# A change to a kernel

A Trainium2 kernel in Tile. Each change is traced through the code before it is run; then its result is given, and at the end why.

## The inputs

From the reference program:

~~~python
D_MODEL = 1024
BATCH = 1
SEQ = 1024
DEPTH = 1
DEC_BATCH = 8
DEC_SEQ = 8
PAST_LEN = 4096
PAGE_SIZE = 128
N_HEADS = 8
N_KV_HEADS = 2
HEAD_DIM = 64
GQA_GROUP = N_HEADS // N_KV_HEADS
IDX_HEADS = 8
IDX_DIM = 64
TOPK_MAX = 256
Q_BLOCK = 128
GLA_HEADS = 4
GLA_DK_TOT = D_MODEL // 2
GLA_DV_TOT = D_MODEL
GLA_DK = GLA_DK_TOT // GLA_HEADS
GLA_DV = GLA_DV_TOT // GLA_HEADS
GATE_RANK = 16
GATE_TAU = 16.0
GLA_CHUNK = 64
D_FF = 4 * D_MODEL
NORM_EPS = 1e-5
DN_ALPHA = (2 * DEPTH) ** 0.25
DN_BETA = (8 * DEPTH) ** -0.25
PROJ_SPLITS = (
    ('q_a', N_HEADS * HEAD_DIM),
    ('k_a', N_KV_HEADS * HEAD_DIM),
    ('v_a', N_KV_HEADS * HEAD_DIM),
    ('q_i', IDX_HEADS * IDX_DIM),
    ('k_i', IDX_DIM),
    ('w_i', IDX_HEADS),
    ('q_b', GLA_DK_TOT),
    ('k_b', GLA_DK_TOT),
    ('v_b', GLA_DV_TOT),
    ('g_b', GLA_DV_TOT),
    ('a_b', GATE_RANK),
    ('gate_a', D_MODEL),
    ('gate_b', D_MODEL),
)
kernel_name = 'dsa_gla_gated_hybrid_step'
def setup_inputs(seed: int = 0) -> dict:
    key = jax.random.key(seed)
    ks = jax.random.split(key, 24)
    f32 = jnp.float32
    n_pages = PAST_LEN // PAGE_SIZE
    used = DEC_BATCH * n_pages
    n_pool = used + max(1, used // 4)
    def nrm(k, shape, scale):
        return jax.random.normal(k, shape, f32) * scale
    page_table = jax.random.permutation(ks[0], n_pool)[:used].reshape(DEC_BATCH, n_pages).astype(jnp.int32)
    return {
        'x_prompt': nrm(ks[1], (BATCH, SEQ, D_MODEL), 1.0),
        'x_sample': nrm(ks[2], (DEC_BATCH, DEC_SEQ, D_MODEL), 1.0),
        'cache_k': nrm(ks[3], (DEPTH, n_pool, PAGE_SIZE, N_KV_HEADS, HEAD_DIM), 1.0),
        'cache_v': nrm(ks[4], (DEPTH, n_pool, PAGE_SIZE, N_KV_HEADS, HEAD_DIM), 1.0),
        'cache_kidx': nrm(ks[5], (DEPTH, n_pool, PAGE_SIZE, IDX_DIM), 1.0),
        'state_gla': nrm(ks[6], (DEPTH, DEC_BATCH, GLA_HEADS, GLA_DK, GLA_DV), 0.5),
        'page_table': page_table,
        'w_in': nrm(ks[7], (DEPTH, D_MODEL, D_IN), D_MODEL ** -0.5),
        'w_alpha2': nrm(ks[8], (DEPTH, GATE_RANK, GLA_DK_TOT), GATE_RANK ** -0.5),
        'b_alpha': nrm(ks[9], (DEPTH, GLA_DK_TOT), 0.1),
        'gla_norm_g': 1.0 + nrm(ks[10], (DEPTH, GLA_DV), 0.02),
        'w_attn_o': nrm(ks[11], (DEPTH, N_HEADS * HEAD_DIM, D_MODEL), (N_HEADS * HEAD_DIM) ** -0.5),
        'w_gla_o': nrm(ks[12], (DEPTH, GLA_DV_TOT, D_MODEL), GLA_DV_TOT ** -0.5),
        'w_out': nrm(ks[13], (DEPTH, D_MODEL, D_MODEL), DN_BETA * D_MODEL ** -0.5),
        'ln1_g': 1.0 + nrm(ks[14], (DEPTH, D_MODEL), 0.02),
        'ln1_b': nrm(ks[15], (DEPTH, D_MODEL), 0.02),
        'w_ff1': nrm(ks[16], (DEPTH, D_MODEL, D_FF), D_MODEL ** -0.5),
        'w_ff2': nrm(ks[17], (DEPTH, D_FF, D_MODEL), DN_BETA * D_FF ** -0.5),
        'ln2_g': 1.0 + nrm(ks[18], (DEPTH, D_MODEL), 0.02),
        'ln2_b': nrm(ks[19], (DEPTH, D_MODEL), 0.02),
    }
def setup_inputs(seed=0):
    import zlib
    import numpy as np
    out = dict(_drawn_inputs(seed))
    spreads = {}
    factors = {'gla_norm_g': 25.03,
     'ln1_g': 2.757,
     'ln1_b': 2.762,
     'ln2_g': 8.436,
     'ln2_b': 8.232,
     'cache_k': 3.815,
     'cache_v': 2.992,
     'cache_kidx': 3.147}
    for name, (base, spread) in spreads.items():
        noise = np.random.default_rng([zlib.crc32(name.encode()), seed]).standard_normal(out[name].shape)
        drawn = base * np.exp(spread * noise) if base else spread * noise
        out[name] = __import__('jax').numpy.asarray(drawn.astype(out[name].dtype))
    for name, factor in factors.items():
        out[name] = (out[name] * factor).astype(out[name].dtype)
    return out
~~~

## The kernel

This version passes the check below. Parts that the changes do not touch are left out, as marked.

~~~python
from collections import deque
from contextlib import ExitStack
import numpy as np
import concourse.bacc as bacc
import concourse.bass as bass
import concourse.tile as tile
from concourse import bass_utils, mybir
from concourse._compat import with_exitstack
from concourse.masks import make_identity
F32 = mybir.dt.float32
F32R = mybir.dt.float32r
BF = mybir.dt.bfloat16
# ... lines 13 to 15 left out
OP = mybir.AluOpType
# ... lines 17 to 19 left out
P = 128
TP = 1024
TS = 64
T = TP + TS
KT = 8
NB = 8
PAST = 4096
KEYS = PAST + TS
HALF = 2048
SW = HALF + TS
# ... lines 30 to 35 stand in the diff
NPG = 34
QIS = 4
NPX = 8
NBP = 32
NBS = 6
NRW = 6
# ... lines 42 to 55 left out
NAHL = 4
# ... lines 57 to 78 left out
def f32(ap):
    return ap.bitcast(F32)
def view(ap, offset, dims):
    return bass.AP(tensor=ap.tensor, offset=ap.offset + offset, ap=[list(d) for d in dims])
class Counted(Exception):
    pass
class Clock:
# ... lines 86 to 93 left out
        self.after = {}
# ... lines 95 to 99 left out
    def take(self, tile, name, tag, bufs):
        k = (name, self.seen.get((name, None), 0))
# ... lines 102 to 105 left out
        if self.uses:
            free = self.free.setdefault(tag, [0.0] * bufs)
            self.left[n] = (self.uses.get(k, 0), tag)
# ... lines 109 to 111 left out
            else:
                t = self.t["pe"] + 3.0
                self.owed[tag] = self.owed.get(tag, 0) + 1
                self.short.append((tag, name))
            self.after[n] = t
        return tile
    def drop(self, n):
        k = self.key.get(n)
# ... lines 120 to 122 left out
        if n in self.left:
# ... lines 124 to 126 left out
            else:
                del self.left[n]
                if self.owed.get(tag, 0):
                    self.owed[tag] -= 1
                else:
                    self.free[tag].append(self.used[n])
    @staticmethod
    def span(ap):
# ... lines 135 to 138 left out
        lo = ap.offset % max(d[0][0], 1)
        return name, lo, lo + 1 + sum((c - 1) * abs(s) for s, c in list(d)[1:])
    def ready(self, ap):
        name, lo, hi = self.span(ap)
        return max((t for a, b, t in self.written.get(name, ()) if a < hi and b > lo), default=0.0)
    def bank(self, tile):
        name = tile.tensor.name
        self.psum.add(name)
        free = [i for i in range(8) if self.banks[i] is None or self.banks[i] not in self.pinned]
        i = min(free, key=lambda i: self.used.get(self.banks[i], 0.0))
        self.after[name] = self.used.get(self.banks[i], 0.0)
        self.banks[i] = name
    def cost(self, e, op, outs, ins):
# ... lines 152 to 157 left out
        if e == "dve":
            return 0.069 + n * {"reciprocal": 0.00625, "tensor_tensor_scan": 0.0021}.get(op, 0.00104) + 0.06 * (aps > 3)
# ... lines 160 to 177 left out
    def note(self, e, op, a, k):
        ap = [x for x in a if isinstance(x, bass.AP)]
        outs = [k[n] for n in ("out", "accum_out") if isinstance(k.get(n), bass.AP)]
        ins = [x for n, x in k.items() if n not in ("out", "accum_out") and isinstance(x, bass.AP)]
        if isinstance(k.get("out"), bass.AP):
# ... lines 183 to 189 left out
        start = max([self.t[e]] + [self.ready(x) for x in ins] + [self.after.get(x.tensor.name, 0.0) for x in outs])
        held = e in self.shared and self.locks(e, op, outs, ins)
        if held:
            for lo, hi in self.shared["pool" if e == "dve" else "dve"]:
                if lo <= start < hi:
                    start = hi
        if e == "act" and "dma" not in op:
            f = {AF.Ln: 1, AF.Sqrt: 2, AF.Exp: 0, AF.Tanh: 0}.get(a[2] if len(a) > 2 else k.get("func"), self.table)
# ... lines 198 to 201 left out
        if held:
            self.shared[e].append((start, end))
        if "dma" in op:
            x = outs[0]
            n = x.size() if callable(x.size) else x.size
            self.ring[e] = max(self.ring.get(e, 0.0), end + 0.6) + 4 * n / 360e3
            if e == "sp":
                self.fly.append(self.ring[e])
            end = self.ring[e] + DMAL
        lag = LAGS.get(e, LAG) + (POOLLAG * (end - start) if e == "pool" and "dma" not in op else 0.0)
        for x in ins + outs:
            name = x.tensor.name
            self.used[name] = max(self.used.get(name, 0.0), end + lag)
        for x in outs:
            name, lo, hi = self.span(x)
            w = [r for r in self.written.get(name, ()) if not (lo <= r[0] and r[1] <= hi)]
            self.written[name] = w + [(lo, hi, end + lag)]
        for x in ins + outs:
            self.drop(x.tensor.name)
class Engine:
    def __init__(self, clock, raw, name):
        self.clock, self.raw, self.name = clock, raw, name
    def __getattr__(self, op):
        f = getattr(self.raw, op)
# ... lines 226 to 230 left out
class Stream:
# ... lines 232 to 240 left out
    def step(self):
# ... lines 242 to 249 left out
        elif y:
            self.need = y
class Order:
# ... lines 253 to 255 left out
    def add(self, gen, engines=("dve", "act"), slack=2.0, margin=None, at=None):
# ... lines 257 to 259 left out
    def run(self, until):
        c = self.clock
        while not all(s.done for s in list(until)):
            now = c.t["pe"]
            best = None
            for s in self.streams:
                w = s.when()
                if w is None:
                    continue
# ... lines 269 to 280 left out
def hybrid_step(ctx, tc, A, O, uses):
# ... lines 282 to 284 left out
    pe, dve, act, pool, sp = eng
    psum = ctx.enter_context(tc.tile_pool(name="psum", bufs=8, space=PSUM))
    dram = ctx.enter_context(tc.tile_pool(name="dram", bufs=1, space=DRAM))
# ... lines 288 to 294 left out
    at_s = [dram.tile([512, 2, 384], F32R, name=f"at_s{c}") for c in range(3)]
    ga_s = [dram.tile([2, P, T], F32, name=f"ga_s{f}") for f in range(8)]
    mk_s = dram.tile([P, 2 * T], BF, name="mk_s")
    def bank(name, pin=False):
        t = psum.tile([P, 512], F32, name=name, tag="bank", bufs=8)
        clock.bank(t)
        if pin:
            clock.pinned.add(t.tensor.name)
        return t
# ... lines 304 to 307 left out
    def xpage(name, dt=F32, shape=(P, 2, 384)):
# ... lines 309 to 312 left out
    env = locals()
    with ExitStack() as ph:
        front(ph, tc, env, A, O)
    with ExitStack() as ph:
        back(ph, tc, env, A, O)
# ... lines 318 to 321 left out
def front(ph, tc, env, A, O):
    nc = tc.nc
    clock = env["clock"]
    pe, dve, act, pool, sp = env["eng"]
    bank, unpin, const, idf = env["bank"], env["unpin"], env["const"], env["idf"]
    qa_s, ka_s, va_s, ob_s, at_s, ga_s = (env[n] for n in ("qa_s", "ka_s", "va_s", "ob_s", "at_s", "ga_s"))
    pgs = ph.enter_context(tc.tile_pool(name="pgs", bufs=1))
    env["deep"] = 1 << 30
    env["alone"] = ()
    gpool = ph.enter_context(tc.tile_pool(name="csg", bufs=1))
    phase = ph.enter_context(ExitStack())
    cs = [phase.enter_context(tc.tile_pool(name="csa", bufs=1, reuse_waits="tile"))]
    order = Order(clock)
    def page(name, dt=F32, shape=None):
        return clock.take(pgs.tile(shape or [P, T], dt, name=name, tag="pg", bufs=NPG), name, "pg", NPG)
# ... lines 337 to 359 left out
    sp.dma_start(ptab, view(A["page_table"], 0, [[0, P], [32, 8], [1, 32]]))
# ... lines 361 to 364 left out
    def w_load(i):
        src, kt, m = jobs[i][0]
        pages = []
        for k0 in range(0, kt, 1024 // m):
            kn = min(1024 // m, kt - k0)
            r = page(f"wr{i}_{k0}", F32, [P, kn, m])
            sp.dma_start(r, src[:, k0:k0 + kn, :])
            pages.append([r, None, kn])
        wt[i] = pages
    def w_split(i):
        for n, e in enumerate(wt[i]):
# ... lines 376 to 382 left out
    def w_get(i):
        while state["split"] <= min(i + (i not in env["alone"]), len(jobs) - 1):
            while state["dma"] <= min(state["split"] + (1 if i < env["deep"] else 2), len(jobs) - 1):
# ... lines 386 to 403 left out
    for c, (c0, n) in enumerate(CH):
# ... lines 405 to 442 left out
    raw = {}
# ... lines 444 to 446 left out
        raw[n] = l = page(f"kir{qq}{p}", F32R, [P, 1024])
        sp.dma_start(f32(l.rearrange("p (g k) -> p g k", g=8)),
                     view(ci_s[p // 2], (p % 2 * 64 + qq * 16) * 8192, [[P, P], [16384, 8], [1, P]]))
    for c, (c0, n) in enumerate(CH):
# ... lines 451 to 525 left out
    def fmajor(w, c, name):
        c0, n = CH[c]
        ps = bank(name, True)
# ... lines 529 to 535 left out
    def to_stacks(ps, c, st):
        c0, n = CH[c]
# ... lines 538 to 545 left out
    def qi_job(f):
        def run(w):
            st = [page(f"qi{2 * f + e}", F32R) for e in range(2)]
# ... lines 549 to 554 left out
    def misc_job(w):
        for c in range(3):
            c0, n = CH[c]
# ... lines 558 to 575 left out
    def qa_job(f):
        def run(w):
            st = [page(f"qa{2 * f + e}", F32R) for e in range(2)]
# ... lines 579 to 629 left out
    def idx_sample():
# ... lines 631 to 668 left out
        def sums(p, r, n, po, first, last):
# ... lines 670 to 712 left out
    def ka_job(w):
        st = [page(f"ka{i}", F32R) for i in range(4)]
        for c in range(3):
            c0, n = CH[c]
# ... lines 717 to 736 left out
    def va_job(w):
        vf[0] = page("vf")
        for c in range(3):
            c0, n = CH[c]
# ... lines 741 to 743 left out
        order.add(va_tail(vf.pop(0)), at=0)
# ... lines 745 to 764 left out
        def __init__(self, name, tiles, sign=0):
# ... lines 766 to 831 left out
        for qt in (0, 1):
# ... lines 833 to 835 left out
    def top_sample():
# ... lines 837 to 857 left out
        lo, hi, nx = g.m, gt_, gc
        dve.tensor_scalar(hi, g.u, 31, -1, op0=OP.arith_shift_right, op1=OP.bitwise_xor)
        dve.scalar_tensor_tensor(g.u, hi, 0x7fffffff, g.u, op0=OP.bitwise_and, op1=OP.bitwise_xor)
        dve.tensor_scalar(lo, g.u, 0xffff, None, op0=OP.bitwise_and)
        dve.tensor_scalar(lo, lo, 1.0, None, op0=OP.add)
        dve.tensor_scalar(hi, lo, 16, None, op0=OP.arith_shift_right)
        dve.tensor_scalar(nx, g.u, 16, None, op0=OP.arith_shift_right)
        dve.tensor_tensor(hi, hi, nx, op=OP.add)
        dve.tensor_scalar(hi, hi, 16, None, op0=OP.logical_shift_left)
        dve.tensor_scalar(lo, lo, 0xffff, None, op0=OP.bitwise_and)
        dve.tensor_tensor(nx, hi, lo, op=OP.bitwise_or)
# ... lines 869 to 876 left out
        ps = pairs(prt[:, 0:2])
# ... lines 878 to 894 left out
        ps = pairs(prt[:, 0:2])
# ... lines 896 to 921 left out
        sp.dma_start(env["mk_s"][:, :SW], mk["s"][:, :SW])
    G = [dict() for _ in range(4)]
    def qkb_job(h, key, scale):
        def run(w):
            t = page(f"g{key}{h}")
            for c in range(3):
                c0, n = CH[c]
                ps = yield from fmajor(w, c, f"{key}b{h}_{c}")
                act.activation(t[:, c0:c0 + n], ps[:, :n], AF.Copy, scale=scale)
            G[h][key] = t
        return run
    def vb_job(h):
        def run(w):
            v = [page(f"gv{h}{i}", F32, [P, 4, 256]) for i in range(2)] + [csg(f"gvs{h % 2}", [P, 256])]
            for t0 in range(0, 9, 2):
                ps = bank("psv", True)
                for t in range(t0, min(t0 + 2, 9)):
                    m = P if t < 8 else TS
# ... lines 940 to 944 left out
                else:
                    act.activation(v[2][:TS], ps[:TS, :256], AF.Copy)
            G[h]["v"] = v
        return run
    def gla_pre(h):
# ... lines 950 to 953 left out
        for c in range(3):
            c0, n = CH[c]
            s = slice(c0, c0 + n)
# ... lines 957 to 986 left out
    def gla(h):
# ... lines 988 to 993 left out
        ps = bank("psas")
        pe.matmul(ps[:TS, :TS], k[:, TP:T], q[:, TP:T], start=True, stop=True)
        pe.transpose(ps[:TS, P:2 * P], k[:, TP:T], idf)
        ats = csg("ats", [TS, TS])
        dve.tensor_tensor(ats, ps[:TS, :TS], bde, op=OP.mult)
        kts = csg("kts", [TS, P])
        act.activation(kts, ps[:TS, P:2 * P], AF.Copy)
        qz = small("gqz", 512).rearrange("p (a b) -> p a b", b=TS)
        pool.tensor_tensor(qz, q[:, None, TP:T].to_broadcast([P, 8, TS]), bcol, op=OP.mult)
        st = {}
        def half(i):
            st[i] = page(f"gst{i}", F32, [P, 4, 256])
            sp.dma_start(st[i], A["state"][4 * i:4 * i + 4, h].rearrange("b k v -> k b v"))
        half(0)
        def sample():
            po = bank("pos", True)
            dve.memset(ssq[64:128, 8:9], 1.0)
            yield [ats, vs[:TS]]
            pe.matmul(po[:TS, :256], ats, vs[:TS], start=True, stop=False)
            for i in range(2):
                kz = small("gkz", 512).rearrange("p (a b) -> p a b", b=P)
                pool.tensor_tensor(kz[:TS], kts[:, None, :].to_broadcast([TS, 4, P]),
                                   brow[:, 4 * i:4 * i + 4, None].to_broadcast([TS, 4, P]), op=OP.mult)
                yield [st[i], qz]
                for b in range(4):
                    pe.matmul(po[:TS, :256], qz[:, 4 * i + b, :], st[i][:, b, :], start=False, stop=i == 1 and b == 3)
                if i == 0:
                    half(1)
                for j in range(2):
                    yield [kz]
                    pu = bank("pus")
                    for x in range(2):
                        pe.matmul(pu[:, x * 256:(x + 1) * 256], kz[:TS, 2 * j + x, :], vs[:TS], start=True, stop=True)
                    for x in range(2):
# ... lines 1028 to 1031 left out
                        dve.scalar_tensor_tensor(st[i][:, b, :], st[i][:, b, :], la, u, op0=OP.mult, op1=OP.add)
                sp.dma_start(O["gla_s"][4 * i:4 * i + 4, h].rearrange("b k v -> k b v"), st[i])
            unpin(po)
            yield [po]
            act.activation(vs[:TS], po[:TS, :256], AF.Square, accum_out=ssq[:TS, 8:9])
            act.activation(vs[:TS], po[:TS, :256], AF.Copy)
# ... lines 1038 to 1055 left out
        at, kt = yield from quads(0)
# ... lines 1057 to 1102 left out
        for ci in range(9):
            v = (va, vb)[ci // 4][:, ci % 4, :] if ci < 8 else vs[:TS]
            m = P if ci < 8 else TS
# ... lines 1106 to 1109 left out
    def g_job(h, j):
        def run(w):
# ... lines 1112 to 1114 left out
            for c in range(3):
                c0, n = CH[c]
# ... lines 1117 to 1120 left out
                for tt in range(c0 // P, (c0 + n + P - 1) // P):
                    x0 = tt * P - c0
                    if tt < 8:
                        pe.transpose(po[:, x0:x0 + P], o[tt // 4][:, tt % 4, js], idf)
                    else:
                        pe.transpose(po[:, x0:x0 + TS], o[2][:TS, js], idf[:TS, :TS])
                dve.scalar_tensor_tensor(t[:, :n], t[:, :n], 1.0, pg[:, :n], op0=OP.add, op1=OP.mult)
                dve.scalar_tensor_tensor(t[:, :n], po[:, :n], gn5[:, j:j + 1], t[:, :n], op0=OP.mult, op1=OP.mult)
                sp.dma_start(ob_s[2 * h + j][:, c0:c0 + n], t[:, :n])
        return run
    def gate_job(f, i):
        def run(w):
            t = page(f"gate{i}{f}")
            for c in range(3):
                c0, n = CH[c]
                ps = yield from fmajor(w, c, f"gate{i}{f}_{c}")
                act.activation(t[:, c0:c0 + n], ps[:, :n], AF.Tanh, scale=0.5)
            sp.dma_start(ga_s[f][i], t)
        return run
    units = [(qt, 2 * g + hp) for g in range(2) for qt in range(7, -1, -1) for hp in range(2)]
# ... lines 1141 to 1143 left out
    def loadq(i):
        if i < len(units):
            qt, hp = units[i]
            qs[i] = clock.take(cs[0].tile([P, 2, P], F32R, name=f"qq{qt}{hp}", tag="qq", bufs=3), f"qq{qt}{hp}", "qq", 3)
            sp.dma_start(f32(qs[i]), f32(qa_s[2 * hp:2 * hp + 2, :, qt * P:(qt + 1) * P].rearrange("h p q -> p h q")))
# ... lines 1149 to 1156 left out
    def at_load():
        yield lambda: s_gl.done and s_tp.done and state["job"] >= mark["start"]
        phase.close()
        cs[0] = ph.enter_context(tc.tile_pool(name="csb", bufs=1, reuse_waits="tile"))
# ... lines 1161 to 1163 left out
    def at_soft():
# ... lines 1165 to 1168 left out
        def norm(x):
# ... lines 1170 to 1172 left out
            done.append((x[0], x[1], x[2]))
            if len(done) == 2:
                soft.append((x[0], [d[2] for d in done]))
# ... lines 1176 to 1178 left out
        for i, (qt, hp) in enumerate(units):
            yield lambda: len(soft) < 2
            loadq(i + 2)
            q = qs.pop(i)
            g = hp // 2
# ... lines 1184 to 1186 left out
            w = (qt + 1) * P
# ... lines 1188 to 1190 left out
            for h in range(2):
                p = pair[:, h] if w <= 512 else page("pp", F32, [P, TP])
                mx = tiny("mx", 4)
                for j in range(nk):
                    k0 = j * 512
                    n = min(512, w - k0)
                    yield [q, ka[0], ka[1]]
                    ps = bank("psq")
                    pe.matmul(ps[:, :n], q[:, h], ka[0][:, k0:k0 + n], start=True, stop=False)
                    pe.matmul(ps[:, :n], q[:, h], ka[1][:, k0:k0 + n], start=False, stop=True)
                    dve.tensor_tensor_reduce(out=p[:, k0:k0 + n], in0=ps[:, :n], in1=mk[qt][:, k0:k0 + n], scale=1.0, scalar=NEG,
# ... lines 1202 to 1205 left out
                fly.append(((qt, hp), h, p, mx))
# ... lines 1207 to 1218 left out
    def at_pv():
        tails = deque()
        def tail(qt, hp, po):
# ... lines 1222 to 1226 left out
            unpin(po)
            yield [o[:64]]
            hl = clock.take(cs[0].tile([P, 256], F32R, name="ahl", tag="ahl", bufs=NAHL), "ahl", "ahl", NAHL)
# ... lines 1230 to 1239 stand in the diff
                if tails[0][1] is None:
                    tails.popleft()
        for _ in units:
            yield lambda: len(soft) > 0
            (qt, hp), pd = soft[0]
            vp = kv["v", hp // 2]
            po = bank("pov", True)[:, :256]
            pend = deque()
            def flush(kt, m, hl, last):
                for j in range(m):
                    for e in range(2):
                        pe.matmul(po, vp[:, kt + j], hl[:, e, 256 * j:256 * j + 256],
                                  start=kt + j + e == 0, stop=last and j == m - 1 and e == 1)
            for kt in range(0, qt + 1, 2):
                yield pd
                m = min(2, qt + 1 - kt)
# ... lines 1256 to 1259 left out
                hl = page("phl", F32R, [P, 2, 512])
                act.activation(hl[:, 0, :256 * m], pt, AF.Copy)
                dve.tensor_sub(hl[:, 1, :256 * m], pt, f32(hl[:, 0, :256 * m]))
                pend.append((kt, m, hl))
# ... lines 1264 to 1275 left out
            tails.append([tail(qt, hp, po), ()])
            kv["pv"] = kv.get("pv", 0) + 1
# ... lines 1278 to 1282 left out
    def job(src, run, cond=None):
        jobs.append([src, run, cond])
# ... lines 1285 to 1294 left out
    def more_gates(n):
        for _ in range(n):
            if gates:
                f, i = gates.pop(0)
# ... lines 1299 to 1318 left out
    def ob_load():
        yield lambda: state["job"] >= merge_at - OBLEAD
        fly = deque()
        for j, s in enumerate((slice(0, 384), slice(384, T))):
            for k in range(8):
                if j == 0:
                    obr.append(page(f"obl{k}", F32R))
# ... lines 1326 to 1328 left out
                fly.append(f32(obr[k][:, s]))
                gone.append((k, s))
    def ob_split():
        for c, (c0, n) in enumerate(CH):
            s = slice(c0, c0 + n)
            for k in range(8):
                yield lambda: any(i == k and o.start <= s.start and s.stop <= o.stop for i, o in gone)
                yield [f32(obr[k][:, s])]
                if c == 0:
                    ob.append((page(f"obh{k}", F32R), obr[k]))
# ... lines 1339 to 1347 left out
    def gated_job(f):
        def run(w):
# ... lines 1350 to 1352 left out
            gt = gts.pop(f)
            for c in range(3):
                c0, n = CH[c]
                if c == 2 and late:
                    late.popleft()()
                s = slice(c0, c0 + n)
# ... lines 1359 to 1365 left out
            late.append(lambda: sp.dma_start(ga_s[f][1], gt))
        return run
    for f in range(8):
        job((A["wgo"][f], 8, P), gated_job(f))
    at = {}
    mix_at = len(jobs)
# ... lines 1372 to 1378 stand in the diff
            at[k, c] = (t[:, 0, :n], t[:, 1, :n])
    gp = {}
    sums = env["sums"] = []
# ... lines 1382 to 1388 stand in the diff
    def mix(i, w):
        f, c = divmod(i, 2)
        if c or i == 0:
            yield [x for k in range(4) for x in at[k, c]]
        if late and c == 0:
# ... lines 1394 to 1400 stand in the diff
        g, t = gp.pop(i)
        dve.scalar_tensor_tensor(g, g, 1.0, ps, op0=OP.add, op1=OP.mult)
# ... lines 1403 to 1409 stand in the diff
        act.activation(m[:, 0], g, AF.Copy, scale=0.5)
        dve.scalar_tensor_tensor(m[:, 1], g, 0.5, f32(m[:, 0]), op0=OP.mult, op1=OP.subtract)
        mg.append((m[:, 0], m[:, 1]))
# ... lines 1413 to 1419 left out
    mg, zt = [], {}
    resid = env["resid"] = []
    rsum = env["rsum"] = env["both"].tile([P, 384], F32, name="rsum", tag="rsum", bufs=1)
    project_at = len(jobs)
    def x_load(f):
        if f < 8:
            zt[f] = env["xpage"](f"zx{f}")
            sp.dma_start(zt[f], A["xT"][f:f + 2, :, 0:384].rearrange("f p t -> p f t"))
    def project_job(f):
        def run(w):
            if f % 2 == 0:
                x_load(f + 2)
            elif late:
                late.popleft()()
            yield [mg[7][1]]
            ps = bank("pwo", True)[:, :384]
            yield from mm3(ps, w[0], w[1], [x[0] for x in mg], [x[1] for x in mg])
# ... lines 1437 to 1441 left out
            elif f:
                pool.tensor_tensor(rsum, rsum, z[:, f % 2], op=OP.add)
            if f % 2:
                resid.append(z)
# ... lines 1446 to 1476 left out
    order.add(at_load(), at=0)
    order.add(ob_load(), engines=(), at=0)
    order.add(ob_split(), slack=1.0, at=2)
    s_pv = order.add(at_pv(), margin=M_PV, at=1)
    s_sf = order.add(at_soft(), margin=M_SF, at=2)
    env.update(ka_n=ka_n, v_n=v_n, ix_k=ix_k, ix_v=ix_v, p_b=p_b, p_q=p_q)
    order.run([s_ip, s_is])
    order.run(list(order.streams))
def back(ph, tc, env, A, O):
    nc = tc.nc
    pe, dve, act, pool, sp = env["eng"]
    clock, bank, unpin, const, lnp = (env[n] for n in ("clock", "bank", "unpin", "const", "lnp"))
    idf = env["idf"]
    order = Order(clock)
    at_s, ga_s = env["at_s"], env["ga_s"]
    ka_n, v_n, ix_k, ix_v, p_b, p_q = (env[n] for n in ("ka_n", "v_n", "ix_k", "ix_v", "p_b", "p_q"))
    pgs = ph.enter_context(tc.tile_pool(name="bpg", bufs=1, reuse_waits="tile"))
    def page(name, dt=F32R):
        return clock.take(pgs.tile([P, 2, 384], dt, name=name, tag="pg", bufs=NBP), name, "bpg", NBP)
    xpage = env["xpage"]
    def wide(name, dt=F32R, shape=(P, 2, 512)):
# ... lines 1498 to 1508 left out
    for name, shape, bufs in (("cw", [P, 2, 512], NCW), ("pg", [P, 2, 384], NBP), ("sm", [P, 384], NBS), ("bw", [P, 2, 512], NBW)):
        pgs.tile(shape, F32, name=f"first_{name}", tag=name, bufs=bufs)
    on = own("on", [P, P])
# ... lines 1512 to 1514 left out
    class Weights:
        def __init__(self, name, make):
            self.name, self.make = name, make
            self.src, self.raw, self.t, self.split = [], deque(), {}, 0
        def add(self, src, k):
            self.src.append((src, k))
            return len(self.src) - 1
        def load(self):
            i = self.split + len(self.raw)
            src, kt = self.src[i]
            rs = []
            if self is W and 3 <= i < 8:
                r = wide(f"{self.name}r{i}", F32, [P, 8, P])
                sp.dma_start(r, src)
                rs = [r[:, 0:4], r[:, 4:8]]
            for k in range(0, 0 if rs else kt, 4):
                r = clock.take(pgs.tile([P, 4, P], F32, name=f"{self.name}r{i}_{k}", tag="rw", bufs=NRW), f"{self.name}r{i}_{k}", "brw", NRW)
                sp.dma_start(r, src[:, k:k + 4, :])
                rs.append(r)
            self.raw.append(rs)
        def landed(self, n):
            return [r for rs in list(self.raw)[:n] for r in rs]
        def ahead(self, i, splits, raws):
            while self.split < min(i + splits + 1, len(self.src)):
                if not self.raw:
                    self.load()
                ts = self.t[self.split] = []
                for k, r in enumerate(self.raw.popleft()):
                    t = self.make(self.split)(f"{self.name}{self.split}_{k}", F32R, [P, 2, 4, P])
                    act.activation(t[:, 0], r, AF.Copy)
                    sub(t[:, 1], r, f32(t[:, 0]))
                    ts.append(t)
                self.split += 1
            while (n := self.split + len(self.raw)) < len(self.src) and sum(map(len, self.raw)) + self.src[n][1] // 4 <= raws:
                self.load()
        def get(self, i, splits=1, raws=4):
            self.ahead(i, splits, raws)
            ts = self.t.pop(i)
            return [t[:, 0, k, :] for t in ts for k in range(4)], [t[:, 1, k, :] for t in ts for k in range(4)]
# ... lines 1554 to 1561 stand in the diff
    V = Weights("v", lambda i: wide)
    def mm3(ps, w, r, ks=None):
        n = len(r)
        for k in ks or range(n):
            pe.matmul(ps, w[0][k], r[k][0], start=k == 0, stop=False)
            pe.matmul(ps, w[0][k], r[k][1], start=False, stop=False)
            pe.matmul(ps, w[1][k], r[k][0], start=False, stop=k == n - 1)
            if k % 2:
                yield ()
# ... lines 1571 to 1577 stand in the diff
            if k == 0:
                pm = bank("plm")
            pe.matmul(pm[:, :n], on, x, start=k == 0, stop=k == len(last))
# ... lines 1581 to 1598 left out
        for j, o in enumerate(off):
# ... lines 1600 to 1607 left out
        for j, o in enumerate(off):
# ... lines 1609 to 1611 left out
        for f in range(10):
            if f < 8:
                dve.scalar_tensor_tensor(z[f], z[f], lnp[:, gi, f:f + 1], r[:, :n], op0=OP.mult, op1=OP.mult)
                run.append(emit(f, z[f], lnp[:, gi + 1, f:f + 1]))
# ... lines 1616 to 1619 left out
        normed.add((tag, c))
    norms = []
    def norm(*a):
        norms.append(order.add(ln(*a), at=sum(not x.done for x in norms)))
    def add(s, z, f):
        if f == 1:
            pool.tensor_tensor(s, z[0], z[1], op=OP.add)
# ... lines 1627 to 1633 stand in the diff
            yield ()
            yield ()
            dve.scalar_tensor_tensor(t[:, 1, :n], z, b, f32(t[:, 0, :n]), op0=OP.add, op1=OP.subtract)
# ... lines 1637 to 1643 stand in the diff
            if f < 8:
                zt.append(make(f"z{f}{c}", F32))
                sp.dma_start(zt[-1][:, :, :n], A["xT"][f:f + 2, :, c0:c0 + n].rearrange("f p t -> p f t"))
        x_load(0)
        for f in range(8):
# ... lines 1649 to 1652 left out
            w = get(f)
            ps = bank("pwo", True)
            yield from mm3(ps[:, :n], w, [mg[k, c] for k in range(8)])
            unpin(ps)
            z.append(zt[f // 2][:, f % 2, :n])
            yield [z[f]]
            dve.scalar_tensor_tensor(z[f], z[f], ALPHA, ps[:, :n], op0=OP.mult, op1=OP.add)
            if f < 7 or c < 2:
                add(s[:, :n], z, f)
        norm(c, z, s[:, :n], 0, emit_h(c), 1)
# ... lines 1663 to 1674 stand in the diff
        norm(0, zs, env["rsum"], 0, emit_h(0), 1)
        yield from outputs(1, lambda f: W.get(f, 2, NRW), page)
    blocks = deque()
    used = []
    kraw, vraw = {}, {}
    tall = own("tall", [P, 4, TS])
# ... lines 1681 to 1683 left out
    def k_load(n):
# ... lines 1685 to 1687 left out
        r = wide(f"ckr{n}", F32)
# ... lines 1689 to 1696 left out
    def k_split(n):
        r = kraw.pop(n)
        h = wide(f"ckh{n}")
        l = wide(f"ckl{n}")
# ... lines 1701 to 1703 left out
    def v_load(n):
# ... lines 1705 to 1707 left out
        r = wide(f"cvr{n}", F32)
# ... lines 1709 to 1713 left out
    def at_scores():
        yield lambda: "start" in flags
        sp.dma_start(msk[:, :SW], env["mk_s"][:, :SW])
        for n in range(KAHEAD):
            k_load(n)
        cb3, cq3 = (wide(f"sel{i}", F32, [P, 1024])[:, :512] for i in range(2))
# ... lines 1720 to 1730 left out
        for p in range(4):
            aq = own("aq", [P, 8, 16], F32R)
            sp.dma_start(f32(aq), f32(env["qa_s"][:, :, TP + 16 * p:TP + 16 * p + 16].rearrange("h p q -> p h q")))
# ... lines 1734 to 1738 left out
            for g in range(2):
                for e in range(2):
                    for par in range(2):
                        r = ((par + e) % 2) * 64
                        x = q6[g * 64:g * 64 + 64, 0, e, 0, 4 * g + par:4 * g + par + 3:2, :]
                        x = view(x, 0, [x.ap[0], [256 + 64, 2], x.ap[1], x.ap[2]])
                        dve.tensor_copy(x, f32(aq[r:r + 64, 4 * g + par:4 * g + par + 3:2]).rearrange("p h (b q) -> p b h q", b=2))
                yield ()
            S = [None] * 4 + [own("ast", [P, TS], bufs=2)]
            mx = own("amx", [P, 9], bufs=2)
            sm = own("asm", [P, 8], bufs=2)
            def scores(ps, n, kb, k0, mcol):
                first = True
                for b2 in range(2):
                    kh, kl = kb[b2]
                    pe.matmul(ps[:, :n], qz[:, b2, 0], kh, start=first, stop=False)
                    pe.matmul(ps[:, :n], qz[:, b2, 0], kl, start=False, stop=False)
                    pe.matmul(ps[:, :n], qz[:, b2, 1], kh, start=False, stop=False)
                    first = False
                hf = min(k0 // HALF, 1)
                pe.matmul(ps[:, :n], selp[:, hf, p, :], msk[:, k0 - hf * HALF:k0 - hf * HALF + n], start=False, stop=True)
                i = k0 // 1024
                so, si = S[i][:, k0 - 1024 * i:k0 - 1024 * i + n], ps[:, :n]
# ... lines 1762 to 1764 left out
            for qq in range(4):
                yield lambda: len(used) >= 4 * (p - 1) + qq
                S[qq] = xpage(f"as{p}{qq}", F32, [P, 1024])
# ... lines 1768 to 1781 left out
            scores(ps, TS, [(ka_n[:, 0], ka_n[:, 1])] * 2, PAST, 8)
# ... lines 1783 to 1793 left out
            blocks.append(S)
    def at_values():
        for p in range(4):
# ... lines 1797 to 1799 left out
            def part(n, src, vb, first, last):
                m = P if n > 1 else TS
# ... lines 1802 to 1804 left out
                pl = xpage("ptl", F32R, [P, 4, 2, 2, 64])
# ... lines 1806 to 1810 left out
                for b2 in range(2):
                    for j in range(n):
                        pe.matmul(po[b2].rearrange("p (l d) -> p l d", l=2), pl[:m, j, b2], vb[b2][:m, :, j, :],
                                  start=first and j == 0, stop=last)
            for blk in range(8):
                n = p * 8 + blk
                r = vraw.pop(n)
                vb = []
                for b2 in range(2):
                    yield [r[:, b2]]
                    t = wide(f"cv{n}{b2}")
                    act.activation(t[:, 0], r[:, b2], AF.Copy)
                    sub(t[:, 1], r[:, b2], f32(t[:, 0]))
                    vb.append(t)
                if blk + VAHEAD < 8:
                    v_load(n + VAHEAD)
                x0 = (blk % 2) * 512
                yield from part(4, S[blk // 2][:, x0:x0 + 512], [t.rearrange("p e (j d) -> p e j d", j=4) for t in vb], blk == 0, False)
                if blk % 2:
                    used.append(0)
# ... lines 1831 to 1835 left out
            for b2 in range(2):
# ... lines 1837 to 1842 left out
                os_.append(o)
            for b2 in range(2):
# ... lines 1845 to 1847 left out
                pe.transpose(pt[:, :TS], os_[b2][:64], idf[:64, :64])
# ... lines 1849 to 1852 left out
        hl = [small(f"tahl{e}", F32R)[:, :4 * TS] for e in range(2)]
        t2 = tall.rearrange("p h q -> p (h q)")
        act.activation(hl[0], t2, AF.Copy)
# ... lines 1856 to 1869 stand in the diff
        gt = {}
        def gates(f):
            if f < 8:
                gt[f] = wide(f"gt{f}", F32, [P, 2, 384])
                sp.dma_start(gt[f][:, :, :n2], ga_s[f][:, :, c2:c2 + n2].rearrange("i p t -> p i t"))
        V.load(), V.load()
        at = []
        for k in range(4):
            t = wide(f"at{k}")
            sp.dma_start(f32(t[:, :, :n2]), f32(at_s[2][k * P:(k + 1) * P, :, :n2]))
            at.append((t[:, 0, :n2], t[:, 1, :n2]))
        gates(0), gates(1)
        def split(f):
            g = gt.pop(f)[:, 0, :n2]
            t = xpage(f"mg{f}2", F32R)
            act.activation(t[:, 0, :n2], g, AF.Copy, scale=0.5)
            dve.scalar_tensor_tensor(t[:, 1, :n2], g, 0.5, f32(t[:, 0, :n2]), op0=OP.mult, op1=OP.subtract)
            mg[f, 2] = (t[:, 0, :n2], t[:, 1, :n2])
        for f in range(8):
            yield V.landed(1 if f else 2)
            w = V.get(f, 1, 1)
            yield [w[1][3]] + [x for k in range(4) for x in at[k]]
            ps = bank("pma", True)
            yield from mm3(ps[:, :n2], w, at)
            unpin(ps)
            g, t = (gt[f][:, i, :n2] for i in range(2))
            yield [g]
            dve.scalar_tensor_tensor(g, g, 1.0, ps[:, :n2], op0=OP.add, op1=OP.mult)
            pool.tensor_tensor(g, g, t, op=OP.add)
            yield [g]
            split(f)
# ... lines 1901 to 1907 stand in the diff
                for k in ks:
                    if f == 0 or len(ks) > 1:
                        yield lambda: (k, c) in hc
                        yield [hc[k, c][1]]
                    h, l = hc[k, c]
                    pe.matmul(ps[f][:, :n], w[0][k], h, start=k == 0, stop=False)
                    pe.matmul(ps[f][:, :n], w[0][k], l, start=False, stop=False)
                    pe.matmul(ps[f][:, :n], w[1][k], h, start=False, stop=k == 7)
                if ks[-1] == 7:
                    unpin(ps[f])
# ... lines 1918 to 1930 stand in the diff
        t = page(f"a{f}{c}")
        act.activation(t[:, 0, :n], r[:, :n], AF.Copy)
# ... lines 1933 to 1939 stand in the diff
            for p, w in zip(ps, ws):
                yield from mm3(p[:, :n], w, r, ks)
        for f, p in enumerate(ps):
            unpin(p)
# ... lines 1944 to 1956 stand in the diff
        if first:
            h, l = hc[f, c]
            dve.scalar_tensor_tensor(o, f32(h), ALPHA, ps[:, :n], op0=OP.mult, op1=OP.add)
            dve.scalar_tensor_tensor(o, f32(l), ALPHA, o, op0=OP.mult, op1=OP.add)
        else:
# ... lines 1962 to 1978 stand in the diff
        for f in range(8):
            W.add(A["wff2"][f][:, k0:k0 + np_, :], np_)
# ... lines 1981 to 2021 stand in the diff
                        if f < 7 or c < 2:
                            add(s[c][:, :n], z[c], f)
                        if f == 7:
# ... lines 2025 to 2028 left out
    order.add(at_values(), margin=M_VA)
    order.add(at_scores(), margin=M_SC)
    order.add(merge(), margin=M_SD)
    order.add(main(), engines=())
# ... lines 2033 to 2035 left out
def arrange(inp):
    f = {k: np.asarray(v) for k, v in inp.items()}
    cont = np.ascontiguousarray
    x = np.concatenate([f["x_prompt"].reshape(TP, 1024), f["x_sample"].reshape(TS, 1024)], 0)
# ... lines 2040 to 2099 left out
~~~

## The check

Each version is built for the chip and then run in the instruction-level simulator with its race detector on. The run must end, and the outputs must be finite and agree with the reference within bounds. A version can fail by a data race, a semaphore race, a deadlock, NaN or inf, wrong values, a read of memory that it has not written, or a refusal by the build. The simulator fills memory that was never written with NaN and refuses most reads of bytes that still belong to an earlier tile. Tile gives a tile its slot at its first write; tiles of one tag take their slots in the order in which the code first writes them, while other ready work may be reordered; a deadlock over slots is found when the kernel is built.

## Change 1, to the kernel above

~~~diff
--- before.py
+++ after.py
@@ -30,6 +30,7 @@
 NPOOL = 320
 TOPK = 256
 CH = ((0, 384), (384, 384), (768, 320))
+BC = ((0, 384), (384, 352), (736, 352))
 BIG = float(2.0 ** 100)
 NEG = -3.0e38
 ALPHA = 2.0 ** 0.25
@@ -1230,10 +1231,11 @@
             act.activation(hl[0:64], o[:64], AF.Copy)
             sub(hl[64:128], o[:64], f32(hl[0:64]))
             yield [hl]
-            c, x0 = qt // 3, (qt % 3) * P
-            for e in range(2):
-                sp.dma_start(view(f32(at_s[c]), 2 * hp * 64 * 768 + e * 384 + x0, [[768, 64], [64 * 768, 2], [1, P]]),
-                             f32(hl[e * 64:e * 64 + 64].rearrange("p (h q) -> p h q", q=P)))
+            for c, (c0, n) in enumerate(BC):
+                lo, hi = max(qt * P, c0), min(qt * P + P, c0 + n)
+                for e in range(2 if lo < hi else 0):
+                    sp.dma_start(view(f32(at_s[c]), 2 * hp * 64 * 768 + e * 384 + lo - c0, [[768, 64], [64 * 768, 2], [1, hi - lo]]),
+                                 f32(hl[e * 64:e * 64 + 64].rearrange("p (h q) -> p h q", q=P)[:, :, lo - qt * P:hi - qt * P]))
         def step():
             while tails and all(clock.ready(x) <= clock.t["pe"] + 0.3 for x in tails[0][1]):
                 tails[0][1] = next(tails[0][0], None)
@@ -1372,7 +1374,7 @@
     env["deep"] = mix_at - DEEP
     env["alone"] = (merge_at,)
     def branch_load(c):
-        n = CH[c][1]
+        n = BC[c][1]
         for k in range(4):
             t = page(f"at{k}{c}", F32R, [P, 2, 384])
             sp.dma_start(f32(t[:, :, :n]), f32(at_s[c][k * P:(k + 1) * P, :, :n]))
@@ -1382,7 +1384,7 @@
     def gp_load(i):
         if i < 16:
             f, c = divmod(i, 2)
-            c0, n = CH[c]
+            c0, n = BC[c]
             t = page("mgp", F32, [P, 2, 384])
             gp[i] = t[:, 0, :n], t[:, 1, :n]
             sp.dma_start(t[:, :, :n], ga_s[f][:, :, c0:c0 + n].rearrange("i p t -> p i t"))
@@ -1394,7 +1396,7 @@
             late.popleft()()
         for x in range(2 if i == 0 else i + GAHEAD, i + GAHEAD + 1):
             gp_load(x)
-        ps = bank("pma", True)[:, :CH[c][1]]
+        ps = bank("pma", True)[:, :BC[c][1]]
         r = [at[k, c] for k in range(4)]
         yield from mm3(ps, w[0], w[1], [x[0] for x in r], [x[1] for x in r])
         unpin(ps)
@@ -1403,7 +1405,7 @@
         if c:
             if f % 2 == 0:
                 sums.append(env["xpage"](f"sum{f}"))
-            dve.tensor_tensor(sums[-1][:, f % 2], g, t, op=OP.add)
+            dve.tensor_tensor(sums[-1][:, f % 2, :BC[c][1]], g, t, op=OP.add)
             return
         dve.tensor_tensor(g, g, t, op=OP.add)
         m = page(f"mg{f}", F32R, [P, 2, 384])
@@ -1554,8 +1556,6 @@
     def w_tile(name, dt, shape):
         return clock.take(pgs.tile(shape, dt, name=name, tag="bw", bufs=NBW), name, "bbw", NBW)
     def place(i):
-        if 12 <= i < 20:
-            return xpage
         return wide if (i < 12 or i >= last_at) and i % 4 >= 2 else w_tile
     flags = set()
     W = Weights("w", place)
@@ -1571,7 +1571,7 @@
     mg, hc, acc = {}, {}, {}
     normed = set()
     def ln(c, z, s, gi, emit, tag):
-        n = CH[c][1]
+        n = BC[c][1]
         last = z[7:] if c == 2 else []
         for k, x in enumerate([s] + last):
             yield [x]
@@ -1627,7 +1627,7 @@
         elif f:
             pool.tensor_tensor(s, s, z[f], op=OP.add)
     def emit_h(c):
-        n = CH[c][1]
+        n = BC[c][1]
         def emit(f, z, b):
             t = page(f"h{f}{c}") if c < 2 else xpage(f"h{f}{c}", F32R)
             act.activation(t[:, 0, :n], z, AF.Identity, bias=b)
@@ -1637,7 +1637,7 @@
             hc[f, c] = (t[:, 0, :n], t[:, 1, :n])
         return emit
     def outputs(c, get, make):
-        c0, n = CH[c]
+        c0, n = BC[c]
         z, zt = [], []
         s = small("ls")
         def x_load(f):
@@ -1663,12 +1663,12 @@
     for f in range(8):
         W.add(A["wout"][f], 8)
     def project():
-        raw, zs = ([x[f][:, i] for f in range(4) for i in range(2)] for x in (env["sums"], env["resid"]))
+        raw, zs = ([x[f][:, i, :BC[c][1]] for f in range(4) for i in range(2)] for c, x in ((1, env["sums"]), (0, env["resid"])))
         for _ in range(7):
             W.load()
         W.ahead(0, 0, NRW)
         for f in range(8):
-            st = page(f"mg{f}")
+            st = page(f"mg{f}")[:, :, :BC[1][1]]
             act.activation(st[:, 0], raw[f], AF.Copy, scale=0.5)
             dve.scalar_tensor_tensor(st[:, 1], raw[f], 0.5, f32(st[:, 0]), op0=OP.mult, op1=OP.subtract)
             mg[f, 1] = (st[:, 0], st[:, 1])
@@ -1856,14 +1856,14 @@
         dve.tensor_sub(hl[1], t2, f32(hl[0]))
         for g in range(2):
             for e in range(2):
-                pool.dma_start(view(f32(at_s[2]), g * 256 * 768 + e * 384 + 256, [[768, 64], [64 * 768, 4], [1, TS]]),
+                pool.dma_start(view(f32(at_s[2]), g * 256 * 768 + e * 384 + 288, [[768, 64], [64 * 768, 4], [1, TS]]),
                                f32(hl[e][g * 64:g * 64 + 64].rearrange("p (h q) -> p h q", h=4)))
         flags.add("samples")
     for f in range(8):
         V.add(A["wao"][f], 4)
     for f in range(8):
         V.add(A["wout"][f], 8)
-    c2, n2 = CH[2]
+    c2, n2 = BC[2]
     def merge():
         yield lambda: "samples" in flags
         yield [at_s[2]]
@@ -1901,7 +1901,7 @@
             gates(f + 2)
         yield from outputs(2, lambda f: V.get(8 + f, 1, 2), wide)
     def ff1_first(ws, c, a):
-        n = CH[c][1]
+        n = BC[c][1]
         ps = [bank("pf1", True) for _ in ws]
         for ks in [[k] for k in range(KFIRST)] + [list(range(KFIRST, 8))]:
             for f, w in enumerate(ws):
@@ -1918,13 +1918,13 @@
                     ff1_out(ps[f], f, c, a)
                 yield ()
     def ff1_unit(w, f, c, a):
-        n = CH[c][1]
+        n = BC[c][1]
         ps = bank("pf1", True)
         yield from mm3(ps[:, :n], w, [hc[k, c] for k in range(8)])
         unpin(ps)
         ff1_out(ps, f, c, a)
     def ff1_out(ps, f, c, a):
-        n = CH[c][1]
+        n = BC[c][1]
         r = small("fr")
         act.activation(r[:, :n], ps[:, :n], AF.Relu)
         dve.tensor_tensor(r[:, :n], r[:, :n], ps[:, :n], op=OP.mult)
@@ -1933,7 +1933,7 @@
         sub(t[:, 1, :n], r[:, :n], f32(t[:, 0, :n]))
         a[f, c] = (t[:, 0, :n], t[:, 1, :n])
     def ff2_pair(ws, c, a, np_):
-        n = CH[c][1]
+        n = BC[c][1]
         r = [a[k, c] for k in range(np_)]
         ps = [bank("pf2", True) for _ in ws]
         for ks in (range(np_ - 1), range(np_ - 1, np_)):
@@ -1944,13 +1944,13 @@
             ff2_out(p, f, c, True)
         yield ()
     def ff2_unit(w, f, c, a, np_, first):
-        n = CH[c][1]
+        n = BC[c][1]
         ps = bank("pf2", True)
         yield from mm3(ps[:, :n], w, [a[k, c] for k in range(np_)])
         unpin(ps)
         return ff2_out(ps, f, c, first)
     def ff2_out(ps, f, c, first):
-        n = CH[c][1]
+        n = BC[c][1]
         if first and f % 2 == 0:
             acc[f // 2, c] = page(f"acc{f}{c}", F32)
         o = acc[f // 2, c][:, f % 2, :n]
@@ -1962,17 +1962,17 @@
             dve.tensor_tensor(o, o, ps[:, :n], op=OP.add)
         return o
     def emit_y(c):
-        c0, n = CH[c]
+        c0, n = BC[c]
         def emit(f, z, b):
             act.activation(z, z, AF.Identity, bias=b)
             sp.dma_start(O["yT"][f][:, c0:c0 + n], z)
             yield ()
         return emit
-    plan = [((0, 1), k, 4) for k in range(0, 32, 4)] + [((2,), k, 8) for k in range(0, 32, 8)]
+    plan = [((0,), 0, 4), ((0,), 4, 4)] + [((0,), k, 8) for k in range(8, 32, 8)] + [((1, 2), k, 4) for k in range(0, 32, 4)]
     first = []
     for cc, k0, np_ in plan:
         first.append(len(W.src))
-        if cc == (2,) and k0 == 0:
+        if cc == (1, 2) and k0 == 0:
             last_at = first[-1]
         for f in range(np_):
             W.add(A["wff1"][k0 + f], 8)
@@ -1981,41 +1981,25 @@
     def feed():
         for i0, (cc, k0, np_) in zip(first, plan):
             a, z, s = {}, {c: [] for c in cc}, {}
-            if k0 == 0:
-                ws = {}
-                for c in cc:
-                    for f in range(np_ + 8):
-                        if c == cc[0]:
-                            ws[f] = W.get(i0 + f, 2 if c == 2 else min(2, np_ + 7 - f), NRW)
-                        if c == 1 and f in (np_ + 3, np_ + 6):
-                            W.ahead(i0 + np_ + 7, (f - np_) // 3, NRW)
-                        w = ws[f] if c < cc[-1] else ws.pop(f)
-                        if f < np_ == 4:
-                            w4 = [w] if f == 0 else w4 + [w]
-                            if f == 3:
-                                yield from ff1_first(w4, c, a)
-                        elif f < np_:
-                            if f == 0:
-                                yield lambda: (1, c) in normed
-                            yield from ff1_unit(w, f, c, a)
-                        elif f == np_:
-                            w0 = w
-                        elif f == np_ + 1:
-                            yield from ff2_pair((w0, w), c, a, np_)
-                        else:
-                            yield from ff2_unit(w, f - np_, c, a, np_, True)
+            def get(f):
+                return W.get(i0 + f, 2, NRW if 2 in cc else 4)
+            if i0 == first[0]:
+                w4 = [W.get(i0 + f, min(2, 3 - f), 4) for f in range(4)]
+                yield from ff1_first(w4, 0, a)
+                del w4
                 flags.add("start")
-                continue
             else:
                 for f in range(np_):
-                    w = W.get(i0 + f, *((2, NRW) if cc == (2,) else ()))
+                    w = get(f)
                     for c in cc:
+                        if k0 == 0 and f == 0:
+                            yield lambda: (1, c) in normed
                         yield from ff1_unit(w, f, c, a)
             for f in range(8):
-                w = W.get(i0 + np_ + f, *((2, NRW) if cc == (2,) else ()))
+                w = get(np_ + f)
                 for c in cc:
-                    n = CH[c][1]
-                    z[c].append((yield from ff2_unit(w, f, c, a, np_, False)))
+                    n = BC[c][1]
+                    z[c].append((yield from ff2_unit(w, f, c, a, np_, k0 == 0)))
                     if k0 + np_ == 32:
                         if f == 0:
                             s[c] = small("ls")
~~~

### Trace

1. The hunks in order.
- `BC` is new: (0,384), (384,352), (736,352).
- `tail` splits each query block's write to `at_s` by BC.
- `branch_load`, `gp_load` and `mix` take BC widths; `sums` is written 352 wide.
- `place` loses its xpage arm for weights 12 to 19.
- `ln`, `emit_h` and `outputs` take BC.
- `project` slices `sums`, `resid` and `mg` pages.
- The sample DMA offset goes from 256 to 288; `c2, n2` come from BC.
- `ff1_*`, `ff2_*` and `emit_y` take BC.
- `plan`, `last_at` and `feed` are reordered: chunk 0 alone, then chunks 1 and 2 together. The tags involved are pg (32), xpage (8), bw, cw, rw (6) and sm (6).

2. Do the BC writes cover `at_s`? For qt=0 only c=0 matches, at offset 0 with 128 columns. For qt=2, 256..384 lands in c=0 at 256. For qt=3, c=1 gets offset 0.
For qt=5 (640..768), c=1 gets lo=640, hi=736: offset 256, 96 columns. c=2 gets lo=736, hi=768: offset 0, 32 columns from source columns 96..128. For qt=6, c=2 gets offset 32; for qt=7, offset 160, ending at 288.
Elsewhere lo>=hi, and `range(2 if lo < hi else 0)` is empty. Samples start at 1024-736=288, and 288+64=352. Every column below 352 of `at_s[2]` is written once, inside rows of 384.

3. Is the new DMA operand legal? The SBUF side is `hl[e*64:e*64+64]` with dim 0 the partition and later dims h (step 128) and q (step 1), so it stays in the row. The Trainium skill's rule that partitions come from dim 0 alone is kept. Both sides have shape [64, 2, hi-lo], with a contiguous last dim. `hi` and `lo` are set before use.

4. Do readers of `at_s[1]` and `at_s[2]` come in code after the writers? c=1 needs qt 3, 4, 5, the same set as under the old 384..768. c=2 now also needs qt=5's last 32 columns. Its reader is `merge` in `back`, issued after `front` has run `order.run(list(order.streams))`, so all tails are drained. DRAM tiles are tracked by Tile. For `at_s[2]` this closes on the order of `front` and `back`.

5. Are `sums` columns 352..383 read while unwritten? The write is `sums[-1][:, f % 2, :BC[c][1]]` under `if c:`, so c=1 and 352. `project` reads `x[f][:, i, :BC[c][1]]` with the pair (1, env["sums"]), so 352. `resid` pairs with 0 and 384, matching `zx` and `rsum`, both 384 wide.
The outer generator evaluates each list with its own c and x. `st` is cut to 352, so ACT and DVE operands agree. In `mix`, ps, g and t are all 352 for c=1. No NaN column enters.

6. Do chunk boundaries agree downstream? `outputs(1)` loads xT columns 384..736, `merge` loads ga_s 736..1088, and `outputs(2)` loads xT 736..1088. `emit_y` writes 0..384, 384..736 and 736..1088, covering T=1088 once. Tiles are 384 or 512 wide and a PSUM bank holds 512 fp32, so 352 fits.
`front` still projects by CH into whole-width pages such as `t = page(f"gate{i}{f}")`, so `ga_s` holds every column regardless of BC.

7. Plan indices: wout is 0..7. Unit (0,),0 has 12 entries, 8..19; (0,),4 is 20..31. Three 8-wide units have 16 entries each, 32..79. (1,2) starts at 80, and `last_at`=80. All starts are divisible by 4.
Feature coverage for chunk 0 is 0..3, 4..7, 8..15, 16..23, 24..31. For 1 and 2 it is eight fours. Each source appears for the right `cc`, and `get` reads the current i0 and cc inside the same iteration.

8. Accumulation: `ff2_unit(..., k0 == 0)` makes first true once per chunk, at k0=0 of (0,) and of (1,2). That allocates `acc` at even f and adds ALPHA*h. All later units add. The end test k0+np_==32 is met by 24+8 and by 28+4. `ff2_pair` is no longer called, and nothing else depends on it.

9. Waits lost with the old block: the first chunk used `ff1_first`, which still does `yield lambda: (k, c) in hc`. Chunks 1 and 2 wait on `(1,c) in normed` at k0=0, f=0, before their first `ff1_unit`; later units follow. `flags.add("start")` is still raised, now after `ff1_first` of chunk 0. `at_scores` needs only that flag.
When it starts, all h0 have been emitted, so reads of `resid` xpages are coded earlier and 8 xpages can return. `sums` were read in `project`.

10. pg slots: during chunk 0, h0 8 + h1 8 + acc0 4 + a 8 = 28. If chunk 1's norm is still running, its `zt` pages add 4, giving 32 = NBP. `mg` (8) is last read in `outputs(1)`, coded before `feed`. In the later phase: h1 8 + acc1 4 + acc2 4 + a 8 = 24, plus 4 for a late acc0 norm = 28. No over-commitment appears.

11. xpage: h2 takes 8, after `mg{f}2` (8) is read in `outputs(2)`. The S tiles of attention are coded before `merge`'s splits, because `"samples" in flags` gates it. Removing weights 12..19 from xpage only relieves the tag.

12. bw: could depth 2 deadlock? Weights 20, 21, 22 need 6 bw tiles; formerly depth 1 needed 4. NBW's value is left out. If it were 4, ACT's split of 22 would wait for 20's matmuls. Those matmuls need only 20's tiles, `hc`, and a bank freed by work coded earlier. They do not need any later ACT write, so PE proceeds and frees the slot: a delay, not a cycle.
In the first unit `min(2, 3 - f)` stops at 11, so 8, 9 use bw and 10, 11 use cw, as the old index rule gave.

13. cw: `W.get(80, 2, NRW)` splits 82, and 82%4=2 puts two tiles in `wide`, before the wait for `(1,2) in normed`. Their release needs chunk 2's h, hence attention and `merge`, which also draw on cw. Does this cycle? The old (2,) phase did the analogous thing: start index 104, weight 106 wide, same wait. The held amount is therefore two tiles in both.
What differs is timing: main arrives earlier, so more attention tiles may be coded after these two. NCW, KAHEAD and VAHEAD are left out, so the sum cannot be formed; this stays an open risk, not a finding.

14. sm and rw: two `ls` tiles live together as in the old (0,1) end. Raws are capped at 4 or NRW=6, within the six rw slots. PSUM pins are one per `ff1_unit` or `ff2_unit`, and four in `ff1_first`, as before.

15. Forecast: widths, offsets, coverage and waits all close. The riskiest new access is qt=5's split write into two `at_s` tiles, closed by `lo, hi = max(qt * P, c0), min(qt * P + P, c0 + n)`. The remaining doubt is a slot deadlock on cw through weight 82 held across the wait for chunk 2, which the printed lines do not establish. A pass is expected.

Verdict before the run: it passes the check (chance of passing: 70 in 100).

### Result

The version deadlocked.

~~~text
DeadlockException: Deadlock detected!
Tile vr0_0_17365 (needed by I-17366, InstDMACopy from kernel.py::228) is waiting for a slot of tag 'rw' of pool 'bpg' (bufs=6); all of that tag's slots are held by wr83_0_16161, wr83_4_16163, wr84_0_16218, wr85_0_16220, wr86_0_16222, wr87_0_16224.
If the tiles on a line above must be live at the same time, raise bufs= for their tag or give some of them another tag.
  line 2070, in kernel: nc = build(arrays, uses)[0]
  line 2063, in build: with tile.TileContext(nc) as tc:
~~~

## Trying a fix

The message says that `vr0_0` of V needs one of six `rw` slots, and `wr83_0`, `wr83_4`, `wr84_0` to `wr87_0` hold them all. Step 14 counted W alone. The change's `get` passes `NRW` for `(1, 2)`: get(80) splits 80 to 82, then loads 83 in two raws and 84 to 87 in one each, six in all. Only then does `feed` wait for `(1, 2) in normed`. That norm needs `merge`, which starts with `V.load(), V.load()`; W's raws are split only after the wait. A repair must leave V two slots, its peak (one raw for kt 4, two for kt 8). Waiting before get(80) does so: get(79) leaves raws of 82 and 83, four slots. Lowering the cap alone would still hold weight 82's two `cw` tiles.

~~~diff
--- before.py
+++ after.py
@@ -1990,9 +1990,9 @@
                 flags.add("start")
             else:
+                if k0 == 0:
+                    yield lambda: all((1, c) in normed for c in cc)
                 for f in range(np_):
                     w = get(f)
                     for c in cc:
-                        if k0 == 0 and f == 0:
-                            yield lambda: (1, c) in normed
                         yield from ff1_unit(w, f, c, a)
             for f in range(8):
~~~

At the wait W holds four `rw` raws and the `bw` tiles of 80 and 81, and no `cw` tile. V's two raws fit, and the six-raw prefetch starts only after every V load is coded. Both norms are still awaited before their features are read. The main risk is a second shortage in `cw`, `bw` or `pg` that the first one hid, since NCW and NBW are not printed and chunk 2 now meets other pages than before. Chance of passing: 77 in 100.

The patched version passed the check.

The run confirms that the wait before `get(80)` cures the fault; the patched version was not run on a chip. It gives up weight 80's `ff1_unit` on chunk 1 and the preload during the wait for chunk 2. Holding the cap at 4 until then would also leave V its two `rw` slots, but it would still hold weight 82's two `cw` tiles. One correction: "get(80) splits 80 to 82, then loads 83" is false. By the end of `get(79)`, 80 and 81 are split and 82 and 83 are loaded; `get(80)` splits 82 and loads 84 to 87.

## Why change 1 failed

The check's rule decides: tiles of one tag are first written in code order, so a load waits for a slot that a split coded after it would free. The splits of 83, 86 and 87 cannot be reordered ahead of `vr0_0`: their `wide` tiles are first written after those of V's first split, which needs `vr0_0`. Those of 84 and 85 go to `bw`, and likely wait for the slots of 80 and 81, whose chunk 2 matmuls need the norm; NBW is left out, so this part is inferred. Before the change, the `(0, 1)` units after the first used the default cap of 4 raws; the first asked for `NRW`, but before `"start"` was raised. `NRW` returned only at `(2,)`, after all eight `(0, 1)` units, likely once `merge` had its loads.

On a chip. The build stops while the instructions are being ordered, so no program exists and nothing reaches a chip.

The trace in hindsight. Step 14 went wrong: "Raws are capped at 4 or NRW=6, within the six rw slots." `V = Weights("v", lambda i: wide)` changes only where splits go; V's `load` takes the same raw tag. Asking at `W.get(80, 2, NRW)` which line frees a raw before `(1, 2) in normed` would have shown the cycle.

Step 13 stood at the right call and the right wait, but followed only `cw`, leaned on the old `(2,)` phase doing "the analogous thing", and left the new timing open. The patched version holds no `cw` tile for W at that wait, so its pass does not settle that step's doubt about `cw`. Step 9 checked that the wait on `normed` exists, not what is held across it. The widths, offsets and `at_s` coverage of steps 2 to 8 agree with the printed lines and with the passing run.

To carry over. When a reordered schedule moves a prefetch ahead of a wait on another stream, add up every user of the prefetch's slot tag at that wait, and check that the awaited stream can still get its slots before the code that frees the prefetched ones.
